# A change to a kernel

A Trainium2 kernel in raw Bass. Each change is traced through the code before it is run; then its result is given, and at the end why.

## The inputs

From the reference program:

~~~python
D_MODEL = 1024
BATCH = 1
SEQ = 512
DEPTH = 2
GRID_W = 64
CTX_LEN = 256
HEAD_DIM = 64
MIX_HALF = D_MODEL // 2
N_MOD = 9
D_FF = ((8 * D_MODEL // 3 + 127) // 128) * 128
EPS = 1e-6
ROPE_THETA = 10000.0
NEG = -1e30
N_EVEN = (DEPTH + 1) // 2
N_ODD = DEPTH // 2
A_HEADS = MIX_HALF // HEAD_DIM
A_KV_HEADS = A_HEADS // 4
WINDOW = 128
A_BLOCK = 128
A_W = A_HEADS * HEAD_DIM
A_KV = A_KV_HEADS * HEAD_DIM
B_GROUPS = MIX_HALF // HEAD_DIM
B_CHUNK = 128
B_W = B_GROUPS * HEAD_DIM
EVEN_SPLIT = [A_W, A_W + A_KV, A_W + 2 * A_KV, A_W + 2 * A_KV + B_W]
EVEN_IN = A_W + 2 * A_KV + 2 * B_W
EVEN_MIX = A_W + B_W
POOL_WINDOWS = (2, 4, 8, 16)
C_GROUPS = len(POOL_WINDOWS)
C_W = MIX_HALF
C_GROUP_W = C_W // C_GROUPS
D_HEADS = MIX_HALF // HEAD_DIM
D_W = D_HEADS * HEAD_DIM
NA_ROWS = 8
NA_COLS = 16
ODD_SPLIT = [C_W, C_W + D_W, C_W + 2 * D_W]
ODD_IN = C_W + 3 * D_W
ODD_MIX = C_W + D_W
DEPTH_2 = 1
HEAD_DIM_2 = 128
DN_HEADS = D_MODEL // 256
CONV_WIDTH = 4
CHUNK = 64
def setup_inputs(seed=0):
    out = dict(first_inputs(seed))
    for name, value in second_inputs(seed + 1).items():
        if name != "x":
            out[name + "_2"] = value
    return out
def setup_inputs(seed=0):
    import zlib
    import numpy as np
    out = dict(_drawn_inputs(seed))
    spreads = {}
    factors = {'ctx': 2.836,
     'a_q_gain': 8.0,
     'a_k_gain': 8.0,
     'a_sink': 8.0,
     'b_v_gain': 7.67,
     'b_bias': 3.44,
     'c_scale': 2.851,
     'd_q_gain': 8.0,
     'd_k_gain': 8.0,
     'd_rpb': 8.0,
     'norm_w_2': 5.685,
     'dn_dt_bias_2': 8.0,
     'dn_norm_w_2': 8.0,
     'q_norm_w_2': 8.0,
     'k_norm_w_2': 8.0}
    for name, (base, spread) in spreads.items():
        noise = np.random.default_rng([zlib.crc32(name.encode()), seed]).standard_normal(out[name].shape)
        drawn = base * np.exp(spread * noise) if base else spread * noise
        out[name] = jnp.asarray(drawn.astype(out[name].dtype))
    for name, factor in factors.items():
        out[name] = (out[name] * factor).astype(out[name].dtype)
    return out
~~~

## The kernel

This version passes the check below. Parts that the changes do not touch are left out, as marked.

~~~python
import concourse.bass as bass
from concourse import mybir
import math
import numpy as np
from contextlib import ExitStack
P = 128
D = 1024
KD = D // P
TX, TC = 512, 256
T = TX + TC
TZ = T + 2
ZROW = T + 64
# ... lines 13 to 34 left out
class Stage:
    def __init__(self, name, tiles, chunks, mode):
        self.name, self.tiles, self.chunks, self.mode = name, tiles, chunks, mode
        self.segs = SEGS[mode]
        self.parts = PARTS_OF["x" if mode == "own_x" else "full" if mode == "full+" else mode]
        self.tokens = T if mode.startswith("full") else TX
        self.biased = mode.endswith("+")
        self.origin = 512 - HALF if mode.startswith("full") else 0
        self.n, self.pitch, self.alone = [], 1024, False
class Tile:
    def __init__(self, n, stage, k):
        self.n, self.stage, self.k = n, stage, k
        self.words = {"ada": 2 * 512, "mod": D}.get(stage.name, stage.chunks * P)
        self.slot, self.free, self.p = None, None, None
def plan():
    stages = []
    for f in range(4):
        for i, (_, pairs) in enumerate(PARTS):
            stages += [Stage(f"ffn{f}_up{i}", 2 * pairs, KD, "full+" if f < 3 else "x"),
                       Stage(f"ffn{f}_down{i}", KD, pairs, "full" if f < 3 else "own_x")]
        if f == 0:
            stages += [Stage("ev_qkv", 7, KD, "full+"), Stage("ev_uv", 8, KD, "full+"),
                       Stage("ev_out", 8, KD, "full")]
            stages[-2].alone = True
# ... lines 59 to 66 stand in the diff
               Stage("br_swa", 8, 4, "own_x"), Stage("out", 8, KD, "x")]
    for s in second:
        s.pitch = 512
    return stages + second
def stream(stages):
    ada, mods = Stage("ada", ADA_START, 2, "own_x"), Stage("mod", sum(MODS.values()), KD, "own_x")
    tiles, left = [], 0
    def add(stage):
        tile = Tile(len(tiles), stage, len(stage.n))
        stage.n.append(tile.n)
        tiles.append(tile)
    for _ in range(ADA_START):
        add(ada)
    for s in stages:
        if s.name.endswith("up0"):
            left = MODS.get(s.name[:4], 0)
        for k in range(s.tiles):
            if left and not (s.name.endswith("up0") and k < 4):
                add(mods)
                left -= 1
            add(s)
    for p, tile in enumerate(x for x in tiles if x.stage is not mods):
# ... lines 89 to 91 left out
def build(nc, t):
# ... lines 93 to 95 left out
    ST = {s.name: s for s in STAGES}
# ... lines 97 to 100 left out
    with ctx:
# ... lines 102 to 106 left out
        def sb(name, at, shape, dt=f32):
# ... lines 108 to 146 left out
        nmx = small("nmx", [4])
        rsum = small("rsum", [4])
# ... lines 149 to 153 left out
        psum = ctx.enter_context(nc.psum_tensor("psum", [P, 4096], f32))
# ... lines 155 to 210 left out
        for i, n_ in enumerate(names):
# ... lines 212 to 226 left out
        for i, n_ in enumerate(names):
# ... lines 228 to 258 left out
        w_hi, w_lo, tile_done, drained = S("w_hi"), S("w_lo"), S("tile_done"), S("drained")
        silu_done, gate_scaled = S("silu_done"), S("gate_scaled")
        DR, SILU, last_in, slot = {}, {}, {}, 1
        for tile in PROD:
            slot = 0 if tile.stage.alone else 1 - slot
# ... lines 264 to 268 left out
            if slot in last_in:
                last = last_in[slot]
                if last.n in DR:
                    tile.free = (drained, DR[last.n])
# ... lines 273 to 292 left out
        def all_drained(stage):
            return DR[stage.n[-1]]
        def acc(n, a, b):
            at = TILES[n].slot * TILES[n].stage.pitch + TILES[n].stage.origin
# ... lines 297 to 324 left out
        def split_hi(act, n):
# ... lines 326 to 331 left out
        def split_lo(dve, n):
# ... lines 333 to 341 left out
        def chunk_products(stage, n, q, xh, xl):
            at = TILES[n].slot * stage.pitch
            for j, (w, x) in enumerate(((wh, xh), (wh, xl), (wl, xh))):
# ... lines 345 to 354 left out
        def products(pe, stage, xh, xl, ready=None, side=None, then=None, own_ready=None, freed=None, first=0):
            if ready:
                first = 2
                pair = stage.n[0:2]
                for q in range(stage.chunks):
                    ready(q)
                    for n in pair:
# ... lines 362 to 380 left out
        def act_tiles(act, stage, use=None):
            for k, n in enumerate(stage.n):
                for m in MODS_BEFORE[n]:
                    split_hi(act, m + AHEAD)
                split_hi(act, n + AHEAD)
                if use:
                    use(n, k)
        def dve_tiles(dve, stage, use):
            for k, n in enumerate(stage.n):
                for m in MODS_BEFORE[n]:
                    split_lo(dve, m + AHEAD)
                split_lo(dve, n + AHEAD)
                use(n, k)
        def drain_row(dve, stage, n, dst, lead=0):
# ... lines 395 to 404 left out
            ins.then_inc(drained, 1)
# ... lines 406 to 413 left out
        def residual(dve, stage, gate, n, k):
# ... lines 415 to 422 left out
            last.then_inc(drained, 1)
# ... lines 424 to 486 left out
        def next_operand(act, k, stage):
            def use(n, c):
                act.wait_ge(drained, DR[n])
# ... lines 490 to 492 left out
        def squares_of(act, k, stage):
            def use(n, c):
                act.wait_ge(drained, DR[n])
# ... lines 496 to 515 left out
        def norm_roots(act, k):
            act.wait_ge(n_sum, k + 1)
            at = norm_first(k)
            nc.scalar.activation(rf[:, at:T], psum[:, NPS + at:NPS + T], ACT.Sqrt,
                                 bias=eps_c[:, 0:1], scale=1.0 / D).then_inc(n_sd, 1)
# ... lines 521 to 545 left out
        def norm_act(act, k, tokens, scale, bias):
            act.wait_ge(n_sum, k + 1)
            nc.scalar.activation(ncol[:, 0:tokens // P], psum[:, NSUM:NSUM + tokens // P], ACT.Sqrt,
                                 bias=eps_c[:, 0:1], scale=1.0 / D).then_inc(n_sd, 1)
            act.wait_ge(mod_done, MOD_OF_NORM[k])
            for c in range(KD):
                act.wait_ge(n_t, c + 1)
                nc.scalar.activation(scr[:, c % 2, 0:tokens], scr[:, c % 2, 0:tokens], ACT.Identity,
                                     bias=bias(c, 0), scale=scale(c, 0)).then_inc(n_zf, 1)
# ... lines 555 to 580 left out
        def ffn_parts(f):
            return [(ST[f"ffn{f}_up{i}"], ST[f"ffn{f}_down{i}"], f * NJ + at) for i, (at, _) in enumerate(PARTS)]
        def ffn_pe(pe, f):
# ... lines 584 to 586 left out
            for up, down, pairs in ffn_parts(f):
                if pairs > f * NJ:
                    products(pe, up, zh, zl)
                elif f < 3:
# ... lines 591 to 594 left out
        def ffn_act(act, f):
# ... lines 596 to 598 left out
            for up, down, pairs in ffn_parts(f):
                def silu(n, j):
# ... lines 601 to 608 left out
                    else:
                        act.wait_ge(gate_scaled, pairs + j // 2 + 1)
                        for g, _, _, a in up.parts:
                            part = to[:, a:a + (TX, TC)[g]]
                            last = nc.scalar.activation(part, part, ACT.Silu,
                                                        bias=gshift[:, j // 2 % 2, g:g + 1])
# ... lines 615 to 617 left out
        def ffn_dve(dve, f):
# ... lines 619 to 622 left out
            for up, down, pairs in ffn_parts(f):
                def hidden(n, j):
# ... lines 625 to 648 left out
                    ins.then_inc(drained, 1)
                    dve.wait_ge(drained, DR[n])
# ... lines 651 to 681 left out
        def c_rows_pool(pool, times):
            if times:
                pool.wait_ge(tile_done, done(EO.n[0]))
                pool.wait_ge(drained, DR[EO.n[0]])
# ... lines 686 to 691 left out
        def mod_rows(dve, n):
# ... lines 693 to 701 left out
            for g in range(both):
                last = nc.vector.scalar_tensor_tensor(w if g == both - 1 else psum[:, MOD_AT:MOD_AT + D], w, 1.0,
                                                      cb[:, g, :], ALU.mult, ALU.mult,
                                                      accum_out=mod[:, layer, kind, c + i, g:g + 1])
# ... lines 706 to 711 left out
        def mod_finish(dve, layer, kind, c, both, ins):
# ... lines 713 to 718 left out
            elif kind in (2, 8):
# ... lines 720 to 803 left out
        def start_act(act):
# ... lines 805 to 808 left out
            for a in (0, 2, 4):
# ... lines 810 to 812 left out
                nc.scalar.activation(xsq[:, 0, :], xin[:, a, :], ACT.Square, accum_out=ssx[:, a:a + 1]).then_inc(x_sq, 1)
# ... lines 814 to 830 left out
            split_hi(act, ADA_START)
            operand_hi(act, 0, 3)
            split_hi(act, ADA_START + 1)
# ... lines 834 to 838 left out
        def start_dve(dve):
# ... lines 840 to 843 left out
            for a in (1, 3, 5):
# ... lines 845 to 847 left out
                nc.vector.scalar_tensor_tensor(xsq[:, 1, :], xin[:, a, :], 1.0, xin[:, a, :], ALU.mult, ALU.mult,
                                               accum_out=ssx[:, a:a + 1]).then_inc(x_sq, 1)
# ... lines 850 to 864 left out
            split_lo(dve, ADA_START)
            operand_lo(dve, 0, 3, scale)
            split_lo(dve, ADA_START + 1)
# ... lines 868 to 927 left out
        def head_roots(act, gr):
            act.wait_ge(hn_mm, gr.items[-1].k + 1)
            nc.scalar.activation(gr.rr[:, 0, 0:gr.total], psum[:, gr.sums:gr.sums + gr.total], ACT.Sqrt,
                                 bias=eps_c[:, 0:1], scale=gr.mean).then_inc(hn_sd, 1)
# ... lines 932 to 961 left out
        at_qk, at_s, at_e, at_p, at_t, at_pc, at_pv, at_o = [S("att_" + x) for x in
            ("scores", "scores_read", "exp", "probs", "transposed", "probs_t", "pv", "out")]
        O0, PT0 = 3072, 2048
        class Unit:
# ... lines 966 to 969 left out
            def probs(self, c, w):
                return self.s[:, self.i % 2, c:c + w]
# ... lines 972 to 977 left out
        def add_units(name, us):
            for i, u in enumerate(us):
# ... lines 980 to 982 left out
        def att_pe(pe, name, fill):
            us = units[name]
            for i in range(len(us) + 2):
                if i < len(us):
                    u = us[i]
                    if i >= 1:
                        pe.wait_ge(at_s, u.u)
# ... lines 990 to 992 left out
                if 1 <= i < len(us) + 1:
# ... lines 994 to 997 left out
                    for j in range(len(u.vals)):
                        last = nc.tensor.transpose(psum[:, PT0 + j * P:PT0 + (j + 1) * P],
                                                   u.probs(j * P, P), ident[:])
                    last.then_inc(at_t, 1)
                if i > 1:
                    u = us[i - 2]
                    pe.wait_ge(at_pc, u.u + 1)
                    if u.i >= 1:
                        pe.wait_ge(at_o, u.u)
                    for j, v in enumerate(u.vals):
# ... lines 1008 to 1011 left out
        def att_act(act, name, fill):
            us = units[name]
            for i in range(len(us) + 2):
# ... lines 1015 to 1021 left out
                if i < len(us):
                    u = us[i]
                    w, k = len(u.vals) * P, u.u % 4
                    act.wait_ge(at_s, u.u + 1)
                    nc.scalar.activation(u.probs(0, w), u.probs(0, w), ACT.Exp, bias=nmx[:, k:k + 1],
                                         accum_out=rsum[:, k:k + 1]).then_inc(at_e, 1)
                fill(ATT_FILLS[i])
        def att_dve(dve, name, fill):
            us = units[name]
            def scale_scores(u):
                w, k = len(u.vals) * P, u.u % 4
                dve.wait_ge(at_qk, u.u + 1)
                if u.i > 1:
                    dve.wait_ge(at_t, u.u - 1)
                for c, cw, m, scale in u.segs:
                    ins = nc.vector.scalar_tensor_tensor(u.probs(c, cw), u.scores(c, cw), scale, m,
                                                         ALU.mult, ALU.add)
                link(dve, "dve", ins)
                link(dve, "dve", nc.vector.reduce_max(nmx[:, k:k + 1], u.probs(0, w), AX.X))
                nc.vector.tensor_scalar(nmx[:, k:k + 1], nmx[:, k:k + 1], -1.0, None, ALU.mult).then_inc(at_s, 1)
            def divide(u):
                w, k = len(u.vals) * P, u.u % 4
                dve.wait_ge(at_e, u.u + 1)
                link(dve, "dve", nc.vector.reciprocal(rinv[:, k:k + 1], rsum[:, k:k + 1]))
                nc.vector.tensor_scalar(u.probs(0, w), u.probs(0, w), rinv[:, k:k + 1], None,
                                        ALU.mult).then_inc(at_p, 1)
            for i in range(len(us) + 2):
                if i < len(us):
                    scale_scores(us[i])
                fill(ATT_FILLS[i])
                if i < len(us):
                    divide(us[i])
                if i > 1:
                    u = us[i - 2]
                    dve.wait_ge(at_pv, u.u + 1)
                    nc.vector.tensor_copy(u.out, u.output()).then_inc(at_o, 1)
# ... lines 1058 to 1070 left out
        class Along:
            def __init__(self, *stages):
                self.units = [(s, k, q) for s in stages for k in range(s.tiles) for q in range(s.chunks)]
# ... lines 1074 to 1085 left out
        def even_pool(pool):
# ... lines 1087 to 1095 left out
            for i, u in enumerate(EUNITS):
# ... lines 1097 to 1100 left out
        class EvenUnit:
            def __init__(self, u, hd, n):
# ... lines 1103 to 1116 left out
                elif n in (1, 2):
                    self.masks = (self.scores(512, 3 * P).rearrange("p (a k) -> p a k", a=3)[:, 0:3:2, :],
                                  ev_mask[:].rearrange("p (a k) -> p a k", a=2))
                elif n < 4:
# ... lines 1121 to 1128 left out
            def probs(self):
                return ev_s[:, self.u % 2, 0:self.w]
# ... lines 1131 to 1165 left out
        def qk_square(act, i):
            row = KROW + i if i < 2 else QROW + i - 2
            act.wait_ge(drained, DR[EQ.n[row]])
# ... lines 1169 to 1171 left out
        def qk_root(act, i):
            act.wait_ge(e_sum, i + 1)
            if i < 2:
                nc.scalar.activation(er[:, 6 * i:6 * i + 6], psum[:, E_SUM + 6 * i:E_SUM + 6 * i + 6], ACT.Sqrt,
                                     bias=eps_c[:, 0:1], scale=1.0 / 64).then_inc(e_root, 1)
            else:
                c = 12 * i - 12
                nc.scalar.activation(er[:, c:c + 12], psum[:, E_SUM + c:E_SUM + c + 12], ACT.Sqrt,
                                     bias=eps_c[:, 2:3], scale=1.0).then_inc(e_root, 1)
# ... lines 1181 to 1202 left out
        def rotate(pe, j):
# ... lines 1204 to 1206 left out
            else:
                pe.wait_ge(drained, DR[EQ.n[row]])
# ... lines 1209 to 1238 left out
        def beside_act(act, run, i, count):
            row = lambda k: ev[:, VVROW + k, :]
            if i in DRAIN:
                k = DRAIN[i]
                act.wait_ge(drained, DR[EU.n[k]])
# ... lines 1244 to 1252 left out
            for s, k, q in run.take(count, True):
                if q == 0:
                    split_hi(act, s.n[k] + AHEAD)
# ... lines 1256 to 1264 left out
            if i == VV_ROOT:
                act.wait_ge(v_sum, 4)
                nc.scalar.activation(vr[:], psum[:, E_SUM + 64:E_SUM + 112], ACT.Sqrt,
                                     bias=eps_c[:, 0:1], scale=1.0 / 64).then_inc(e_root, 1)
        def beside_dve(dve, run, i, count):
# ... lines 1270 to 1282 left out
            for s, k, q in run.take(count, True):
                if q == 0:
                    split_lo(dve, s.n[k] + AHEAD)
# ... lines 1286 to 1328 left out
        def cat_hi(act, j):
# ... lines 1330 to 1332 left out
            else:
                act.wait_ge(at_o, 12 * (c - 4) + 12)
# ... lines 1335 to 1344 left out
        def even_pe(pe):
# ... lines 1346 to 1380 left out
            pe.wait_ge(drained, all_drained(EQ))
            pe.wait_ge(ev_mask_in, 16)
            def score(i):
                u = EUNITS[i]
                pe.wait_ge(zq_in, i + 2)
                if i == SECOND_S:
                    pe.wait_ge(drained, all_drained(EU))
                elif i:
                    pe.wait_ge(at_e, i if i < SECOND_S else i - 1)
# ... lines 1390 to 1396 left out
            def transposes(i):
# ... lines 1398 to 1401 left out
                for j in range(len(u.vals)):
                    last = nc.tensor.transpose(psum[:, E_PT + j * P:E_PT + (j + 1) * P],
                                               u.probs()[:, j * P:(j + 1) * P], ident[:])
                last.then_inc(at_t, 1)
            def values(i):
                u = EUNITS[i]
                pe.wait_ge(at_pc, i + 1)
                if i >= 1:
                    pe.wait_ge(at_o, i)
                for j, v in enumerate(u.vals):
# ... lines 1412 to 1437 left out
        def even_act(act):
# ... lines 1439 to 1451 left out
            for i in range(NE + 2):
                if i < NE:
                    u = EUNITS[i]
                    act.wait_ge(at_s, i + 1)
                    nc.scalar.activation(u.probs(), u.scores(u.c0, u.w), ACT.Exp, bias=nmx[:, u.k:u.k + 1],
                                         scale=er[:, u.factor:u.factor + 1],
                                         accum_out=rsum[:, u.k:u.k + 1]).then_inc(at_e, 1)
                    nc.scalar.activation(esink[:, u.k:u.k + 1], cols[:, SINK + u.hd:SINK + u.hd + 1], ACT.Exp,
                                         bias=nmx[:, u.k:u.k + 1]).then_inc(at_sink, 1)
# ... lines 1461 to 1466 left out
                if i >= 2:
                    u = EUNITS[i - 2]
                    act.wait_ge(at_pv, i - 1)
                    nc.scalar.activation(u.out, psum[u.r, E_OUT:E_OUT + P], ACT.Copy).then_inc(at_o, 1)
# ... lines 1471 to 1474 left out
            def squares_before(n, k):
                if k:
                    act.wait_ge(drained, DR[EO.n[k - 1]])
# ... lines 1478 to 1481 left out
            for c in range(KD):
                if c < KD - 1:
                    act.wait_ge(z_free, c + 1)
                else:
                    act.wait_ge(drained, DR[EO.n[c]])
                operand_hi(act, 2, c)
            square(act, 2, KD - 1, T)
        def even_dve(dve):
# ... lines 1490 to 1517 left out
            def divide(i):
                u = EUNITS[i]
                r = slice(u.k, u.k + 1)
                dve.wait_ge(at_sink, i + 1)
                link(dve, "dve", nc.vector.tensor_tensor(rsum[:, r], rsum[:, r], esink[:, r], ALU.add))
                link(dve, "dve", nc.vector.reciprocal(rinv[:, r], rsum[:, r]))
                nc.vector.tensor_scalar(u.probs(), u.probs(), rinv[:, r], None, ALU.mult).then_inc(at_p, 1)
            def maximum(i):
                u = EUNITS[i]
                m = nmx[:, u.k:u.k + 1]
# ... lines 1528 to 1531 left out
                nc.vector.tensor_scalar(m, m, er[:, 48 + u.factor:49 + u.factor], nsinks[:, u.hd:u.hd + 1],
                                        ALU.mult, ALU.min).then_inc(at_s, 1)
            dve.wait_ge(ev_mask_in, 16)
            for i in range(NE + 2):
                if SECOND_S <= i < NE:
                    maximum(i)
                if 1 <= i <= NE:
                    divide(i - 1)
# ... lines 1540 to 1546 left out
                if i - 1 in CAT_STEPS:
                    cat_lo(dve, CAT_STEPS[i - 1])
            cat_lo(dve, 7)
            dve.wait_ge(mod_done, 12)
            def out_tile(n, k):
                if k == KD - 1:
                    for c in range(4):
                        operand_lo(dve, 2, c, norm_scale(2))
                residual(dve, EO, lambda c, g: mod[:, 0, 5, c, g:g + 1], n, k)
                if k >= 2:
                    add_squares(dve, 2, k - 2, T)
            dve_tiles(dve, EO, out_tile)
            for c in range(4, KD):
                operand_lo(dve, 2, c, norm_scale(2))
            for c in (KD - 2, KD - 1):
                add_squares(dve, 2, c, T)
        OX, OKV0, OKV, OO = ST["od_in_x"], ST["od_in_kv0"], ST["od_in_kv"], ST["od_out"]
        od_loaded = S("od_loaded")
        nb_in = [S("nb_loaded0"), S("nb_loaded1")]
        q_padded = S("odd_query_padded")
# ... lines 1567 to 1574 stand in the diff
        def columns_first(ap):
# ... lines 1576 to 1584 stand in the diff
                if self.n < 3:
                    at, self.bias = self.n * P, nbias[:, self.hd % 2, 0:512]
                    self.keys = [(k[:, at:at + 256], 0, 256), (k[:, TX:T], 256, 256)]
                    tiles = (self.n, self.n + 1, 4, 5)
                else:
                    self.bias = nbias[:, self.hd % 2, 256:768]
                    self.keys = [(k[:, TX:T], 0, 256), (k[:, 0:P], 256, P), (k[:, 3 * P:TX], 256 + P, P)]
                    tiles = (4, 5, 0, 3)
                self.vals = [ovt[:, a, self.m * P:(self.m + 1) * P] for a in tiles]
                self.query = query_tile(ox[:, self.m if self.hd % 2 else 4 + self.m, :], self.n)
                if self.n < 3:
                    self.out = [(0, 64 + self.n * P, P)]
                else:
# ... lines 1598 to 1624 stand in the diff
        def roots(k):
            return 2 * k + 1
        def factors(k):
            return 2 * k + 2
        def turned(m, part):
            return 4 * m + 2 * part + 1
        def copied(m, part):
            return 4 * m + 2 * part + 2
        def kv_done(m, v):
            return DR[OKV0.n[v]] if m == 0 else DR[OKV.n[2 * m - 2 + v]]
        def odd_pool(pool):
            pool.wait_ge(tile_done, done(OX.n[0] - 1))
            pool.dma_start(wpool[:], t["wpool"]).then_inc(od_loaded, 16)
            pool.dma_start(pcnt[:], t["c_pcnt"]).then_inc(od_loaded, 16)
            for hd in range(2):
                pool.dma_start(nbias[:, hd % 2, :], t["nbias"][hd]).then_inc(nb_in[hd % 2], 16)
            pool.wait_ge(pool_mm, 4)
            for m in range(4):
                nc.gpsimd.memset(ox[0:64, m, :], 0.0)
# ... lines 1644 to 1647 left out
            for hd in range(2, 8):
                pool.wait_ge(at_s, OU0 + 4 * (hd - 1))
                pool.dma_start(nbias[:, hd % 2, :], t["nbias"][hd]).then_inc(nb_in[hd % 2], 16)
        def pool_sum(pe, g):
# ... lines 1652 to 1655 left out
            nc.tensor.matmul(psum[:, POOL_AT[g]:POOL_AT[g] + TX], wpool[:, g, :], ox[:, g, :],
                             start=True, stop=True).then_inc(pool_mm, 1)
        def pool_copy(act, g):
            act.wait_ge(pool_mm, g + 1)
            nc.scalar.activation(h[:, 2 * g:2 * g + 2, TX:T], psum[:, POOL_AT[g]:POOL_AT[g] + TX]
                                 .rearrange("p (a n) -> p a n", a=2), ACT.Copy,
                                 scale=cols[:, CS + g:CS + g + 1]).then_inc(pool_cp, 1)
        def q_square(act, m):
            act.wait_ge(drained, DR[OX.n[4 + m]])
# ... lines 1665 to 1667 left out
        def q_sum(pe, m):
            pe.wait_ge(o_sq, m + 1)
            for n in range(4):
                c = O_AUX + 8 * m + 2 * n
# ... lines 1672 to 1674 left out
        def k_square(act, m):
            act.wait_ge(drained, kv_done(m, 0))
# ... lines 1677 to 1680 left out
        def k_sum(pe, m):
# ... lines 1682 to 1686 left out
            for a in range(6):
                c = O_AUX + 2 * a
# ... lines 1689 to 1693 left out
        def od_root(act, k):
# ... lines 1695 to 1698 left out
            nc.scalar.activation(f, psum[:, O_AUX:O_AUX + f.shape[-1]], ACT.Sqrt,
                                 bias=eps_c[:, 0:1], scale=1.0 / 64).then_inc(o_factors, 1)
# ... lines 1701 to 1709 left out
        def odd_spread(pe, m, part):
# ... lines 1711 to 1714 left out
            for a in range(first, end):
                c = O_AUX + (a - first) * P
# ... lines 1717 to 1719 left out
        def odd_k_norm(dve, m, part):
# ... lines 1721 to 1723 left out
            nc.vector.scalar_tensor_tensor(k, k, cols[:, DK:DK + 1], psum[:, O_AUX:O_AUX + (end - first) * P],
                                           ALU.mult, ALU.mult).then_inc(o_kn, 1)
        def v_turn(pe, m, part):
            if part:
                pe.wait_ge(o_vals, copied(m, 0))
            else:
                pe.wait_ge(drained, kv_done(m, 1))
                pe.wait_ge(o_kn, 2 * m + 2)
            first, end = SPANS[part]
            for a in range(first, end):
                c = O_AUX + (a - first) * P
                last = nc.tensor.transpose(psum[:, c:c + P], okv[:, 4 + m, a * P:(a + 1) * P], ident[:])
            last.then_inc(o_vals, 1)
        def v_copy(act, m, part):
            act.wait_ge(o_vals, turned(m, part))
            first, end = SPANS[part]
            nc.scalar.activation(ovt[:, first:end, m * P:(m + 1) * P], psum[:, O_AUX:O_AUX + (end - first) * P]
# ... lines 1741 to 1753 left out
        def odd_cat_hi(act, c):
            if c == 0:
                act.wait_ge(tile_done, done(OKV.n[-1]))
            if c < 4:
                act.wait_ge(pool_cp, c + 1)
            else:
                act.wait_ge(at_o, OU0 + 8 * (c - 4) + 8)
# ... lines 1761 to 1766 left out
        def odd_pe(pe):
            def border(k):
                if k >= 6:
                    pool_sum(pe, k - 6)
                    q_sum(pe, k - 6)
            products(pe, OX, zh, zl, **beside_first(pe, 4), then=border)
            def later(k):
                if k == 0:
                    pool_sum(pe, 2)
                    pool_sum(pe, 3)
                q_sum(pe, 2 + k)
            products(pe, OKV0, zh, zl, then=later)
            run = Along(OKV)
            for turn, count in enumerate(OD_BEFORE):
                if turn == 1:
                    k_sum(pe, 0)
                if turn in (2, 3):
                    odd_spread(pe, 0, turn - 2)
                if turn == 4:
                    v_turn(pe, 0, 0)
# ... lines 1787 to 1800 stand in the diff
            def transposes(i):
                u = OUNITS[i]
                pe.wait_ge(at_p, u.u + 1)
                if i:
                    pe.wait_ge(at_pc, u.u)
                for j in range(4):
                    last = nc.tensor.transpose(psum[:, O_PT + j * P:O_PT + (j + 1) * P],
                                               u.probs()[:, j * P:(j + 1) * P], ident[:])
                last.then_inc(at_t, 1)
            def values(i):
                u = OUNITS[i]
# ... lines 1812 to 1819 stand in the diff
                last.then_inc(at_pv, 1)
            for i in range(NO + 3):
                if i < NO:
                    score(i)
                along_pe(pe, run, od_chunks(i))
                if 2 <= i < NO + 2:
                    transposes(i - 2)
                if i >= 3:
                    values(i - 3)
                if i in K_SUM:
                    k_sum(pe, K_SUM[i])
                if i in K_SPREAD:
                    odd_spread(pe, K_SPREAD[i], 0)
                if i in K_LATER:
                    odd_spread(pe, K_LATER[i], 1)
                if i in V_TURN:
                    v_turn(pe, V_TURN[i], 0)
# ... lines 1837 to 1844 stand in the diff
        def odd_act(act):
            def along(n, k):
                if k == 0:
                    norm_roots(act, 4)
                if k >= 6:
                    q_square(act, k - 6)
            act_tiles(act, OX, along)
            def later(n, k):
                for g in ((0, 1), (2, 3))[k]:
                    pool_copy(act, g)
                q_square(act, 2 + k)
            act_tiles(act, OKV0, later)
            run = Along(OKV)
            for turn, count in enumerate(OD_BEFORE):
                if turn == 0:
                    k_square(act, 0)
                    od_root(act, 0)
                if turn == 1:
                    od_root(act, 1)
                    k_repeat(act, 0)
                if turn == 4:
                    v_copy(act, 0, 0)
# ... lines 1867 to 1883 stand in the diff
                    for c, to, w in u.out:
                        ins = nc.scalar.activation(ox[u.r, 4 + u.m, to:to + w], u.sums()[u.r, c:c + w], ACT.Copy)
                    ins.then_inc(at_o, 1)
                if i in K_SQUARE:
                    k_square(act, K_SQUARE[i])
                if i in K_SUM:
                    od_root(act, K_SUM[i] + 1)
                if i in K_FACTOR:
                    k_repeat(act, K_FACTOR[i])
                if i in V_TURN:
# ... lines 1894 to 1900 stand in the diff
            act_tiles(act, OO, squares_of(act, 5, OO))
        def beside_splits(eng, run, count, split):
            for s, k, q in run.take(count):
                if q == 0:
                    split(eng, s.n[k] + AHEAD)
        def odd_dve(dve):
            link(dve, "dve", nc.vector.tensor_scalar(cols[:, DK:DK + 1], cols[:, DK:DK + 1], cols[:, DQ:DQ + 1], 0.125,
                                                     ALU.mult, ALU.mult))
            def drain_columns(stage, n, dst, turned=0):
                dve.wait_ge(tile_done, done(n))
                for g, s, e, a in stage.parts:
                    x, to, f = acc(n, a, a + e - s), dst[:, s:e], rf[:, TC:T] if g == 0 else rf[:, 0:TC]
                    if g:
                        ins = nc.vector.tensor_tensor(to, x, f, ALU.mult)
                        continue
                    x, to, f = rows_first(x), columns_first(to), rows_first(f)
                    for first, end in ((turned, GW), (0, turned))[:1 + (turned > 0)]:
                        at = (first - turned) % GW
                        ins = nc.vector.tensor_tensor(to[:, :, at:at + end - first], x[:, :, first:end],
# ... lines 1920 to 1924 left out
                ins.then_inc(drained, 1)
            def pool_group(g):
                if g == 0:
                    dve.wait_ge(drained, DR[OX.n[3]])
# ... lines 1929 to 1953 left out
            dve_tiles(dve, OKV0, lambda n, k: drain_columns(OKV0, n, okv[:, 4 * k]))
            def drain_kv(k):
                drain_columns(OKV, OKV.n[k], okv[:, k % 2 * 4 + k // 2 + 1])
            run = Along(OKV)
            for turn, count in enumerate(OD_BEFORE):
                if turn in (0, 1):
                    od_reciprocal(dve, turn)
                if turn in (2, 3):
                    odd_k_norm(dve, 0, turn - 2)
                beside_splits(dve, run, count, split_lo)
            def scale_scores(u):
                m = nmx[:, u.k:u.k + 1]
                dve.wait_ge(at_qk, u.u + 1)
                if u.i > 2:
                    dve.wait_ge(at_t, u.u - 2)
                if u.n == 0:
                    dve.wait_ge(nb_in[u.hd % 2], 16 * (u.hd // 2 + 1))
                link(dve, "dve", nc.vector.scalar_tensor_tensor(u.probs(), u.scores(), u.scale, u.bias,
                                                                ALU.mult, ALU.add))
                link(dve, "dve", nc.vector.reduce_max(m, u.probs(), AX.X))
                nc.vector.tensor_scalar(m, m, -1.0, None, ALU.mult).then_inc(at_s, 1)
            def divide(u):
                r = slice(u.k, u.k + 1)
                dve.wait_ge(at_e, u.u + 1)
# ... lines 1978 to 1996 stand in the diff
            dve.wait_ge(mod_done, 30)
            drain_residual(dve, OO, lambda c, g: mod[:, 1, 5, c, g:g + 1], 5)
        DI, DZ, GD = ST["dn_in"], ST["dn_z"], ST["gates_dn"]
        SW = [ST[f"swa{hd}_in"] for hd in range(4)]
        BD, SZ, GS, BS, OU = ST["br_dn"], ST["swa_z"], ST["gates_swa"], ST["br_swa"], ST["out"]
        dn_loaded, conv_d, conv_s, ba_mm, ba_w, z_silu, gates_d, dn_fin, dn_hi, dn_lo = [S(x) for x in
            ("dn_loaded", "conv_done", "conv_silu", "ba_sum", "ba_split", "z_silu", "decay_done",
             "dn_gated", "dn_hi", "dn_lo")]
        s_zero, dmask_loaded, x_out, x_back = [S(x) for x in
            ("state_zero", "dn_masks_loaded", "x_put_away", "x_taken_back")]
        g_sig, sz_silu = S("gates_sig"), S("swz_silu")
        BA0, BAR = 1024, 1536
        ba_rows, ba_cp = S("ba_rows"), S("ba_rows_copied")
        ALOG, DTB = 35, 39
        BETA, SPX, SPM, SPE, GG, EAL, NAB = 0, 1, 2, 3, 4, 5, 6
        SM = 7
        def along_pe(pe, run, count, then=None):
            for s, k, q in run.take(count):
                n = s.n[k]
# ... lines 2016 to 2023 left out
        def along_act(act, run, count, use):
# ... lines 2025 to 2027 left out
            for s, k, q in run.take(count):
                if q == 0:
                    split_hi(act, s.n[k] + AHEAD)
                if q == s.chunks - 1:
                    run.late.append((s, k))
        def along_dve(dve, run, count, drain):
# ... lines 2034 to 2036 left out
            for s, k, q in run.take(count):
                if q == 0:
                    split_lo(dve, s.n[k] + AHEAD)
# ... lines 2040 to 2063 left out
        def bank(b, n=512):
# ... lines 2065 to 2068 left out
        def dn_pool(pool):
            pool.wait_ge(drained, all_drained(ST["ffn3_down2"]))
# ... lines 2071 to 2081 left out
        def dn_cols_pe(pe, pair):
            w = waiter(pe)
            for a in pair:
# ... lines 2085 to 2114 left out
        def dn_invert_pe(pe, pair):
            w = waiter(pe)
            for a in pair:
# ... lines 2118 to 2123 left out
            for lv in LV:
                for a in pair:
# ... lines 2126 to 2135 left out
                for a in pair:
# ... lines 2137 to 2148 left out
            for a in pair:
# ... lines 2150 to 2158 left out
        def dn_state_pe(pe, pair, fill):
            w = waiter(pe)
            def new_values(a, half):
                if a + half == 0:
                    pe.wait_ge(s_zero, 1)
                elif half:
                    w(dd, "s0", a)
                elif a % 2:
# ... lines 2167 to 2169 left out
                elif a % 2 == 0:
# ... lines 2171 to 2193 left out
            a0, a1 = pair
# ... lines 2195 to 2212 left out
        def dn_pair_act(act, pair, fill):
# ... lines 2214 to 2216 left out
            w(dp, "col", pair[1])
            for a in pair:
                run(dncol[:, SM + 3 * (a % 2), 0:8], bank(GCOL, 16)[:, a % 2 * 8:a % 2 * 8 + 8])
            for a in pair:
                buf, sm = dnbs[a % 2], SM + 3 * (a % 2)
                w(dd, "dl", a)
                nc.scalar.activation(dncol[:, sm + 1, 0:4], dncol[:, sm, 0:4], ACT.Exp)
                run(dncol[:, sm + 1, 4:8], dncol[:, sm, 8:12], ACT.Exp)
# ... lines 2225 to 2227 left out
                run(buf["wt"][:], bank4(ROW), ACT.Exp)
                w(dd, "et", a)
                run(buf["et"][:], buf["et"][:], ACT.Exp)
            fill(HEADS)
            for a in pair:
                w(dp, "ut", a)
                run(dnbs[a % 2]["tt"][:], bank4(ROW + a % 2))
            for lv in LV:
                for a in pair:
                    w(dp, f"x{lv}", a)
                    run(dnbs[a % 2]["xx"][:], bank4(XB[a % 2]))
            for a in pair:
# ... lines 2240 to 2242 left out
            for a in pair:
# ... lines 2244 to 2247 left out
        def dn_pair_dve(dve, pair, fill):
# ... lines 2249 to 2254 left out
            for a in pair:
# ... lines 2256 to 2258 left out
            for a in pair:
# ... lines 2260 to 2290 left out
            for lv in LV:
                if lv < 5:
                    for a in pair:
# ... lines 2294 to 2296 left out
                for a in pair:
# ... lines 2298 to 2304 left out
            for a in pair:
# ... lines 2306 to 2318 left out
        def dn_pe(pe):
# ... lines 2320 to 2331 left out
            for c in range(KD):
                for j, (x, w) in enumerate(((zh, wbah), (zh, wbal), (zl, wbah))):
# ... lines 2334 to 2346 left out
            for pair in PAIRS:
                dn_cols_pe(pe, pair)
                for a in pair:
                    dn_head_pe(pe, a)
                fill(HEADS)
                dn_invert_pe(pe, pair)
                dn_state_pe(pe, pair, fill)
# ... lines 2354 to 2357 left out
        def dn_act(act):
# ... lines 2359 to 2381 left out
            act.wait_ge(drained, all_drained(DZ))
# ... lines 2383 to 2390 left out
            link(act, "act", nc.scalar.activation(dncol[:, SPE, :], dncol[:, SPM, :], ACT.Exp))
            nc.scalar.activation(dncol[:, EAL, 0:4], cols[:, ALOG:ALOG + 4], ACT.Exp)
            nc.scalar.activation(dncol[:, SPE, :], dncol[:, SPE, :], ACT.Ln, bias=eps_c[:, 1:2]).then_inc(sp_s, 1)
            fill(GATES0)
            act.wait_ge(x_out, 16)
            for pair in PAIRS:
                dn_pair_act(act, pair, fill)
# ... lines 2398 to 2408 left out
        def drain_gate(dve):
            def use(s, k):
                n = s.n[k]
                dve.wait_ge(tile_done, done(n))
                nc.vector.tensor_tensor(gate_room(k), halves(acc(n, 0, TX)), halves(rf[:, TC:T]),
                                        ALU.mult).then_inc(drained, 1)
            return use
        def dn_dve(dve):
            dve.wait_ge(tile_done, done(DI.n[0] - 1))
            link(dve, "dve", nc.vector.memset(dn[:, :, 0:4], 0.0))
            def conv(n, m):
                if m == 0:
                    dve.wait_ge(dn_loaded, 32)
                dve.wait_ge(drained, DR[n])
# ... lines 2423 to 2468 left out
            for pair in PAIRS:
                dn_pair_dve(dve, pair, fill)
# ... lines 2471 to 2506 left out
        def swa_pool(pool):
# ... lines 2508 to 2510 left out
            pool.wait_ge(at_o, NU_ODD + 16)
# ... lines 2512 to 2521 left out
        def sw_square(act, hd, m):
            i = 6 * hd + m
            act.wait_ge(drained, DR[SW[hd].n[m]])
# ... lines 2525 to 2527 left out
        def sw_drain(dve, hd, n, m):
            dve.wait_ge(tile_done, done(n))
            nc.vector.tensor_tensor(blocks(sx[hd % 2][:, m, :]), order(acc(n, 0, TX)), order(rf[:, TC:T]),
                                    ALU.mult).then_inc(drained, 1)
# ... lines 2532 to 2556 left out
        def swa_pe(pe):
# ... lines 2558 to 2561 left out
            for hd in range(4):
# ... lines 2563 to 2566 left out
                pe.wait_ge(drained, all_drained(SW[hd]))
                pe.wait_ge(at_o, NU_ODD + 4 * hd)
# ... lines 2569 to 2599 left out
        def swa_act(act):
# ... lines 2601 to 2603 left out
            def along_first(n, k):
                if k == 0:
                    act.wait_ge(drained, all_drained(GD))
# ... lines 2607 to 2610 left out
            for hd in range(4):
# ... lines 2612 to 2615 left out
                nc.scalar.activation(swr[:, hd % 2, 0:12], psum[:, SW_SUMS:SW_SUMS + 12], ACT.Sqrt,
                                     bias=eps_c[:, 3:4], scale=1.0)
                nc.scalar.activation(swr[:, hd % 2, 12:24], psum[:, SW_SUMS + 12:SW_SUMS + 24], ACT.Sqrt,
                                     bias=eps_c[:, 0:1], scale=1.0 / P).then_inc(sw_root, 1)
# ... lines 2620 to 2629 left out
        def swa_dve(dve):
# ... lines 2631 to 2634 left out
            def drain(s, k):
                n = s.n[k]
                if s is BD:
                    dve.wait_ge(g_sig, 2)
                    dve.wait_ge(tile_done, done(n))
                    nc.vector.tensor_tensor(gate_room(k), halves(acc(n, 0, TX)), gate_room(k),
                                            ALU.mult).then_inc(drained, 1)
                elif s is SZ:
                    dve.wait_ge(tile_done, done(n))
                    nc.vector.tensor_tensor(szt[:, k, :], acc(n, 0, TX), rf[:, TC:T], ALU.mult).then_inc(drained, 1)
# ... lines 2645 to 2647 left out
            for hd in range(4):
# ... lines 2649 to 2656 left out
                dve.wait_ge(drained, all_drained(SW[hd]))
# ... lines 2658 to 2678 left out
        def tail_pe(pe):
# ... lines 2680 to 2682 left out
            def transpose_chunk(c):
                pe.wait_ge(drained, DR[OU.n[c]])
# ... lines 2685 to 2697 left out
        def tail_act(act):
            act.wait_ge(drained, all_drained(SZ))
            nc.scalar.activation(szt[:], szt[:], ACT.Silu).then_inc(sz_silu, 1)
            def sigmoid_of(n, k):
# ... lines 2702 to 2704 left out
                act.wait_ge(drained, DR[n])
# ... lines 2706 to 2719 left out
        def tail_dve(dve):
            def gates(n, k):
                if k == 0:
                    dve.wait_ge(sz_silu, 1)
                    dve.wait_ge(at_o, NU_ODD + 16)
# ... lines 2725 to 2729 left out
                nc.vector.tensor_tensor(gs[:, k, :], acc(n, 0, TX), rf[:, TC:T], ALU.mult).then_inc(drained, 1)
            dve_tiles(dve, GS, gates)
            def gate_swa(n, k):
                dve.wait_ge(tile_done, done(n))
                dve.wait_ge(gs_sig, k + 1)
                nc.vector.tensor_tensor(gs[:, k, :], acc(n, 0, TX), gs[:, k, :], ALU.mult).then_inc(drained, 1)
                dve.wait_ge(drained, DR[n])
# ... lines 2737 to 2822 left out
def shape_constants():
# ... lines 2824 to 2859 left out
    j, at = i // 32, i % 32 * 16 + i // 32 * 4
# ... lines 2861 to 2865 left out
    for g, w in enumerate((2, 4, 8, 16)):
# ... lines 2867 to 2879 left out
def lay_out(inp):
# ... lines 2881 to 2895 left out
    for i, (at, pairs) in enumerate(PARTS):
# ... lines 2897 to 2950 left out
~~~

## The check

Each version is built for the chip and then run in the instruction-level simulator with its race detector on. The run must end, and the outputs must be finite and agree with the reference within bounds. A version can fail by a data race, a semaphore race, a deadlock, NaN or inf, wrong values, a read of memory that it has not written, or a refusal by the build. The simulator fills memory that was never written with NaN and refuses most reads of bytes that still belong to an earlier tile.

## Change 1, to the kernel above

~~~diff
--- before.py
+++ after.py
@@ -59,8 +59,6 @@
         if f == 2:
             stages += [Stage("od_in_x", 8, KD, "x+"), Stage("od_in_kv0", 2, KD, "full+"),
                        Stage("od_in_kv", 6, KD, "full+"), Stage("od_out", 8, KD, "x")]
-            stages[-2].alone = True
-            stages[-1].pitch = 512
     second = [Stage("dn_in", 12, KD, "x"), Stage("dn_z", 4, KD, "x"), Stage("gates_dn", 8, KD, "x")]
     second += [Stage(f"swa{h}_in", 9, KD, "x") for h in range(4)]
     second += [Stage("br_dn", 8, 4, "own_x"), Stage("swa_z", 4, KD, "x"), Stage("gates_swa", 8, KD, "x"),
@@ -1567,8 +1565,8 @@
         pool_in, pool_mm, pool_cp = S("pooled"), S("pool_sum"), S("pool_copied")
         o_sq, o_sum, o_factors, o_rep, o_spr, o_kn, o_vals, o_cat_hi, o_cat_lo = [S("odd_" + x) for x in
             ("sq", "sum", "factors", "repeated", "spread", "k_normed", "values_turned", "cat_hi", "cat_lo")]
-        O_S, O_PT, O_AUX, O_OUT = 1024, 2048, 2560, 3072
-        POOL_AT = (2048, 3072, 3584, 2048)
+        O_S, O_PT, O_AUX, O_OUT = (2048, 512), 2560, 3072, 3584
+        POOL_AT = (2048, 2560, 3584, 2048)
         GW, GH = 64, 8
         def rows_first(ap):
             return ap.rearrange("p (r c) -> p r c", c=GW)
@@ -1576,9 +1574,12 @@
             return ap.rearrange("p (c r) -> p r c", r=GH)
         def query_tile(ap, n):
             return ap[:, n * P:(n + 1) * P]
+        OD_BEFORE = (2, 1, 1, 1, 1)
+        OD_CHUNKS = [2, 2, 2, 2, 2, 2, 1, 1] * 3
         class OddUnit:
             def __init__(self, i):
                 self.i, self.u, self.hd, self.n = i, total["u"] + i, i // 4, i % 4
+                self.pair = i >= len(OD_CHUNKS)
                 self.m, self.k = self.hd // 2, self.u % 4
                 self.r = slice(self.hd % 2 * 64, self.hd % 2 * 64 + 64)
                 k = okv[:, self.m, :]
@@ -1598,27 +1599,25 @@
                     self.out = [(0, 448, 64), (64, 0, 64)]
                 self.scale = orr[:, 8 * self.m + 2 * self.n + self.hd % 2:8 * self.m + 2 * self.n + self.hd % 2 + 1]
             def scores(self):
-                return psum[:, O_S + self.i % 2 * 512:O_S + self.i % 2 * 512 + 512]
+                at = O_S[self.pair and self.i % 2]
+                return psum[:, at:at + 512]
             def probs(self):
                 return od_s[:, self.i % 3, :]
             def sums(self):
-                return psum[:, O_OUT + self.i % 2 * 512:O_OUT + self.i % 2 * 512 + P]
+                return psum[:, O_OUT + self.i % 4 * P:O_OUT + self.i % 4 * P + P]
         OUNITS = [OddUnit(i) for i in range(32)]
         NO = len(OUNITS)
         OU0 = total["u"]
         total["u"] += NO
         NU_ODD = total["u"]
-        OD_BEFORE = (2, 1, 1, 1, 1)
-        OD_CHUNKS = [2, 2, 2, 2, 2, 2, 1, 1] * 3
         assert sum(OD_BEFORE) + sum(OD_CHUNKS) == OKV.tiles * KD
         OD_END = [next(i for i in range(24) if sum(OD_BEFORE) + sum(OD_CHUNKS[:i + 1]) >= KD * (k + 1))
                   for k in range(OKV.tiles)]
         def od_chunks(i):
             return OD_CHUNKS[i] if i < len(OD_CHUNKS) else 0
         OD_DRAIN = {e + 1: k for k, e in enumerate(OD_END)}
-        K_SUM, K_FACTOR, K_SPREAD, K_LATER = [{e + a: k // 2 + 1 for k, e in enumerate(OD_END) if k % 2 == 0}
-                                              for a in (2, 3, 4, 5)]
-        K_SQUARE = {e + 1: k // 2 + 1 for k, e in enumerate(OD_END) if k % 2 == 0}
+        K_SQUARE, K_SUM, K_FACTOR, K_SPREAD, K_LATER = [
+            {e + a: k // 2 + 1 for k, e in enumerate(OD_END) if k % 2 == 0} for a in (2, 2, 3, 4, 5)]
         V_TURN, V_LATER = [{e + a: k // 2 + 1 for k, e in enumerate(OD_END) if k % 2} for a in (2, 3)]
         OD_CAT = {25: (0, 1), 26: (2, 3), 27: (4,), 28: (5,), 29: (6,)}
         OD_OUT = {27: 0, 28: 1, 29: 2, 30: 3, 31: 4, 32: 5, 33: 6}
@@ -1787,14 +1786,17 @@
                 chunks_pe(pe, run, count)
             v_turn(pe, 0, 1)
             pe.wait_ge(pool_cp, 4)
-            pe.wait_ge(drained, all_drained(OKV0))
             def score(i):
                 u = OUNITS[i]
                 if i % 4 == 0:
                     pe.wait_ge(q_padded, 2 * u.m + 2)
                     pe.wait_ge(o_kn, 2 * u.m + 2)
-                if i >= 2:
+                if u.pair:
+                    if i == len(OD_CHUNKS):
+                        pe.wait_ge(drained, all_drained(OKV))
                     pe.wait_ge(at_s, u.u - 1)
+                elif i:
+                    pe.wait_ge(at_s, u.u)
                 for k, c, w in u.keys:
                     last = nc.tensor.matmul(u.scores()[:, c:c + w], u.query, k, start=True, stop=True)
                 last.then_inc(at_qk, 1)
@@ -1812,8 +1814,8 @@
                 pe.wait_ge(at_pc, u.u + 1)
                 if i % 8 == 0:
                     pe.wait_ge(o_vals, copied(u.m, 1))
-                if i >= 2:
-                    pe.wait_ge(at_o, u.u - 1)
+                if i >= 4:
+                    pe.wait_ge(at_o, u.u - 3)
                 for j, v in enumerate(u.vals):
                     last = nc.tensor.matmul(u.sums(), v, od_pt[:, i % 2, j * P:(j + 1) * P],
                                             start=j == 0, stop=j == 3)
@@ -1837,8 +1839,6 @@
                 if i in V_LATER:
                     v_turn(pe, V_LATER[i], 1)
                 if i in OD_OUT:
-                    if OD_OUT[i] == 0:
-                        pe.wait_ge(drained, all_drained(OKV))
                     out_chunk(pe, OD_OUT[i])
             out_chunk(pe, KD - 1)
             products(pe, OO, zh, zl, first=2)
@@ -1867,17 +1867,18 @@
                 beside_splits(act, run, count, split_hi)
             v_copy(act, 0, 1)
             for i in range(NO + 3):
+                if i < NO:
+                    u = OUNITS[i]
+                    act.wait_ge(at_s, u.u + 1)
+                    nc.scalar.activation(u.probs(), u.probs(), ACT.Exp, bias=nmx[:, u.k:u.k + 1],
+                                         accum_out=rsum[:, u.k:u.k + 1]).then_inc(at_e, 1)
+                beside_splits(act, run, od_chunks(i), split_hi)
                 if 2 <= i < NO + 2:
                     u = OUNITS[i - 2]
                     act.wait_ge(at_t, u.u + 1)
                     if i >= 4:
                         act.wait_ge(at_pv, u.u - 1)
                     nc.scalar.activation(od_pt[:, i % 2, :], psum[:, O_PT:O_PT + 512], ACT.Copy).then_inc(at_pc, 1)
-                if i < NO:
-                    u = OUNITS[i]
-                    act.wait_ge(at_s, u.u + 1)
-                    nc.scalar.activation(u.probs(), u.probs(), ACT.Exp, bias=nmx[:, u.k:u.k + 1],
-                                         accum_out=rsum[:, u.k:u.k + 1]).then_inc(at_e, 1)
                 if i >= 3:
                     u = OUNITS[i - 3]
                     act.wait_ge(at_pv, u.u + 1)
@@ -1894,7 +1895,6 @@
                     v_copy(act, V_TURN[i], 0)
                 if i in V_LATER:
                     v_copy(act, V_LATER[i], 1)
-                beside_splits(act, run, od_chunks(i), split_hi)
                 for c in OD_CAT.get(i, ()):
                     odd_cat_hi(act, c)
             odd_cat_hi(act, KD - 1)
@@ -1978,19 +1978,19 @@
                 link(dve, "dve", nc.vector.reciprocal(rinv[:, r], rsum[:, r]))
                 nc.vector.tensor_scalar(u.probs(), u.probs(), rinv[:, r], None, ALU.mult).then_inc(at_p, 1)
             for i in range(NO + 3):
+                if i < NO:
+                    scale_scores(OUNITS[i])
+                if 1 <= i <= NO:
+                    divide(OUNITS[i - 1])
                 if i in OD_DRAIN:
                     drain_kv(OD_DRAIN[i])
                 if i in K_FACTOR:
                     od_reciprocal(dve, K_FACTOR[i] + 1)
-                if i < NO:
-                    scale_scores(OUNITS[i])
-                beside_splits(dve, run, od_chunks(i), split_lo)
-                if 1 <= i <= NO:
-                    divide(OUNITS[i - 1])
                 if i in K_SPREAD:
                     odd_k_norm(dve, K_SPREAD[i], 0)
                 if i in K_LATER:
                     odd_k_norm(dve, K_LATER[i], 1)
+                beside_splits(dve, run, od_chunks(i), split_lo)
                 for c in OD_CAT.get(i - 1, ()):
                     odd_cat_lo(dve, c)
             odd_cat_lo(dve, KD - 1)
~~~

### Trace

1. The diff, hunk by hunk.
- `plan`: `od_in_kv` loses `alone`, so its tiles alternate slots; `od_out` returns to pitch 1024.
- PSUM map: `O_S` = (2048, 512), `O_PT` 2560, `O_AUX` 3072, `O_OUT` 3584; `POOL_AT[1]` 2560.
- `OD_BEFORE`, `OD_CHUNKS` move up; `pair` is true for i >= 24.
- `scores()` uses `O_S[pair and i % 2]`; `sums()` is 3584 + (i % 4)·128; `K_SQUARE` moves from e+1 to e+2.
- `score`: the wait on `all_drained(OKV0)` goes; new `at_s` waits; `all_drained(OKV)` at i = 24.
- `values`: the `at_o` wait becomes `u.u - 3` for i >= 4.
- The `all_drained(OKV)` wait before `out_chunk` goes.
- `odd_act`: Exp and `split_hi` go to the top of the trip.
- `odd_dve`: `scale_scores`, `divide` go first, `split_lo` goes last.

2. Banks, at 512 fp32 columns each. `OKV` is "full+": origin `512 - HALF`, pitch 1024, so slot 0 lies in banks 0-1 and slot 1 in banks 2-3. Scores take bank 4 (bank 1 for odd i >= 25), `O_PT` bank 5, `O_AUX` bank 6. `sums()` gives 3584, 3712, 3840, 3968: all four in bank 7. Before, the two sums were at 3072 and 3584, banks 6 and 7. `O_S[False]` indexes as 0, which Python allows. `HALF` and the end of the `acc` formula are left out.

3. Loop constants. The running chunk count starts at 6 and reads 8, 10, 12, 14, 16, 18, 19, 20 for i = 0..7, then 22, 24, 26, 28, 30, 32, 33, 34, then 36, 38, 40, 42, 44, 46, 47, 48. `OD_END` = [0, 4, 9, 13, 18, 23]; 48 = 6·8 matches the assert. `OD_DRAIN` = {1, 5, 10, 14, 19, 24}. `K_SQUARE` = `K_SUM` = {2, 11, 20}.

4. Is the score bank overwritten while read? For 1 <= i < 24, `pe.wait_ge(at_s, u.u)` needs `scale_scores` of unit i−1 finished; its read of `u.scores()` is linked ahead of the `at_s` increment. For pair units, `at_s >= u.u - 1` covers unit i−2. At i = 24 that covers unit 22, yet unit 23 also used 2048. The added `all_drained(OKV)` is raised by `drain_kv(5)` in DVE trip 24, placed after `scale_scores(OUNITS[24])`, which waits on `at_qk` of unit 24.

5. That order needs following. PE, i = 24: `pe.wait_ge(drained, all_drained(OKV))` stands before the matmuls that increment `at_qk` for unit 24. DVE, trip 24: `if i < NO: scale_scores(OUNITS[i])` begins with `dve.wait_ge(at_qk, u.u + 1)`, and only afterwards comes `if i in OD_DRAIN: drain_kv(OD_DRAIN[i])`. `all_drained(OKV)` is `DR[stage.n[-1]]`, tile k = 5. `OD_END[5]`: the count first reaches 48 at i = 23 (i = 16: 36, 17: 38, 18: 40, 19: 42, 20: 44, 21: 46, 22: 47, 23: 48). So `OD_DRAIN[24]` = 5. PE waits for the drain of tile 5, DVE holds that drain behind a wait for PE's score 24. Could `drained` reach the value otherwise? In `odd_dve`'s loop only `drain_columns` increments it, five times before trip 24, one short of `DR[OKV.n[5]]`. The printed increments of `drained` are all on DVE. The cycle is closed on every schedule that reaches trip 24.

6. Does something fail earlier? Bank 7 first. PE `values(j)` runs in trip j+3 after `at_pc >= u.u + 1` and, for j >= 4, `at_o >= u.u - 3`, which covers the copy out of unit j−4 only. ACT in trip t runs: Exp(t), `od_pt` copy of unit t−2 (`at_pc`), then the out copy of unit t−3 after `at_pv`. `values(1)` needs `at_pc` of unit 1, raised in ACT trip 3, directly before the out copy of unit 0 in the same trip. So that wait does not cover the out copy of unit 0, which reads 3584..3712 while `values(1)` writes 3712..3840.

7. Is there a transitive order? On PE, `values(1)` in trip 4 follows `score(4)`, chunks and `transposes(2)`. `transposes(2)` waits `at_pc >= u.u` (unit 1's copy, ACT trip 3, before the out copy) and `at_p` of unit 2; `divide(2)` waits `at_e` of unit 2, ACT trip 2. `score(4)` waits `at_s` of unit 3, whose DVE predecessor `divide(1)` knows only Exp(1); `divide(2)` follows it. The remaining path is `along_pe` in trip 4, which needs split weights. `split_hi` runs `AHEAD` tiles early, at q == 0: chunks taken are 6-7 in trip 0, 8-9 in trip 1, 14-15 in trip 4, 16-17 in trip 5. Trips 2 to 4 hold no q == 0, so ACT raises no `w_hi` between the out copy in trip 3 and PE's trip 4. `odd_spread(pe, 1, 0)` at `K_SPREAD` = 4 would wait on `k_repeat` (ACT trip 3, after the out copy), but it is placed after `values(i - 3)` in the trip. No printed line orders ACT's read of unit 0's sums with PE's write of unit 1's sums.

8. What that overlap is. The bytes are disjoint; the bank is the same. A matmul into `u.sums()` writes all 128 partitions (M = 128 from `v`), and ACT reads partitions `u.r` = 0:64. The Trainium skill, "PSUM — Partial Sum Buffer", states that two engines on one bank and quadrant collide even at disjoint columns, and that guarding must be by bank, not address. The `start=j == 0` flag clears only bits, so unit 0's data stay intact. The unordered pair arises at PE trip 4, twenty trips before the cycle of step 5, and the check counts a bank conflict as a race.

9. Earlier still? `K_SQUARE` and `K_SUM` both at trip 2: ACT runs `k_square` then `od_root`; PE's `k_sum` sits between; its waits are left out, and the order square, sum, root has no cycle. `k_square(1)` needs the drain in DVE trip 1, after `divide(0)`, which needs Exp(0): met. `score(0)` at 2048 follows `pool_cp >= 4`, which covers `POOL_AT` 2048, 2560 and 3584. The removed `all_drained(OKV0)` guarded scores at 1024, no longer used. Slot reuse for `OKV` goes through `tile.free`, partly left out. `split_lo` last in the DVE trip: the first use of tile n + `AHEAD` depends on `AHEAD`, left out. In trips 0 to 3 no printed cycle appears.

10. Weighing. The deadlock at i = 24 holds on every schedule, so a pass is not expected. The bank 7 pair lacks an ordering on every schedule too, and it is met at trip 4, well before trip 24; raw Bass has no build-time slot check that would report the cycle first. If the detector judged by bytes alone, the run would proceed to the hang. With bank conflicts counted, the forecast is a race in bank 7 between `values(1)` and ACT's copy of unit 0, with the deadlock second.

Verdict before the run: it fails with a data race (chance of passing: 2 in 100).

### Result

The version failed with a data race.

~~~text
PsumBankConflict: PSUM bank conflict (core 0): PE WRITE(psum) and the earlier Activation READ(psum) both use PSUM bank 7, partitions 0-31, and nothing orders them: the earlier instruction is Activation instruction #790 and engine PE is only synchronized with Activation instructions through #789.
Prior Instruction I-3187 : ACT Activation wait:S[att_pv]>=49 out=[dt.float32@ox_105_set+2112:[[4096, 64], [1, 128]]] in=[dt.float32@psum_set+3584:[[4096, 64], [1, 128]], 0, 1, 0] func=ActivationFunctionType.Copy  update:S[att_out]++1
Current Instruction I-23355 :  PE Matmult wait:S[att_probs_t]>=50 out=[dt.float32@psum_set+3712:[[4096, 128], [1, 128]]] in=[dt.float32@od_pt_110_set+512:[[1024, 128], [1, 128]], dt.float32@ovt_108_set+512:[[3072, 128], [1, 128]]] start_tensor_calc=True stop_tensor_calc=False tile_size=(128, 128) tile_position=(0, 0) 
~~~

## Trying a fix

Steps 6 to 8 found it: ACT `I-3187`, at `att_pv` 49, reads unit 0 at 3584; PE `I-23355`, at `att_probs_t` 50, writes unit 1 at 3712, bank 7. `at_o >= u.u` is needed. Step 5's cycle needs the drain wait at unit 25, with `at_s >= u.u` at unit 24.

~~~diff
--- before.py
+++ after.py
@@ -1792,6 +1792,6 @@
                     pe.wait_ge(q_padded, 2 * u.m + 2)
                     pe.wait_ge(o_kn, 2 * u.m + 2)
-                if u.pair:
-                    if i == len(OD_CHUNKS):
+                if i > len(OD_CHUNKS):
+                    if i == len(OD_CHUNKS) + 1:
                         pe.wait_ge(drained, all_drained(OKV))
                     pe.wait_ge(at_s, u.u - 1)
@@ -1815,6 +1815,6 @@
                 if i % 8 == 0:
                     pe.wait_ge(o_vals, copied(u.m, 1))
-                if i >= 4:
-                    pe.wait_ge(at_o, u.u - 3)
+                if i >= 1:
+                    pe.wait_ge(at_o, u.u)
                 for j, v in enumerate(u.vals):
                     last = nc.tensor.matmul(u.sums(), v, od_pt[:, i % 2, j * P:(j + 1) * P],
~~~

Each `values` now follows the previous unit's copy, made one ACT trip earlier, so bank 7 is ordered without a cycle. Unit 24 reuses 2048 after unit 23's `at_s`; unit 25 enters bank 1 after `drain_kv(5)` in DVE trip 24, which needs only score 24. `OO` stays in banks 0 and 2 and starts at trip 27. The remaining risk is an unordered access to the moved banks in left-out lines, such as `O_AUX`; a pass is likelier. Chance of passing: 82 in 100.

The patched version passed the check.

The run confirms that both edits together pass, not either hunk alone; the patched version was not run on a chip. The patch cures the race and gives up the overlap of `values` with the previous unit's copy, so four offsets in bank 7 gain nothing. The forecast's "needs only score 24" is false: DVE trip 24 also waits on `at_t`, `at_e` and `tile_done`. That the edit at unit 24 leaves no score in a bank still being drained rests on `HALF` and the left-out end of `acc`, which set the banks of the `OKV` slots.

## Why change 1 failed

The rule comes from the Trainium skill, "PSUM — Partial Sum Buffer": two engines may not use one bank and quadrant unordered, even at disjoint columns. The original alternated banks 6 and 7, so `at_o >= u.u - 1` covered the bank's last reader.

For the hang that step 5 traced, the rule is that an engine may not wait for an increment which another engine makes only after a wait on the first engine's later work. The old wait stood at trip 27, after every score that DVE trip 24 needs.

On a chip, an overlap in time would raise `PSUM_COLLISION` (status 1004) and could give the copy wrong data (not run).

The trace in hindsight. Steps 6 to 8 decided it and hold. The result settles step 10's doubt (the detector judges by bank) and step 7's search for a transitive order. Step 5's hang was never run: the race ended the first run, and the patched version moves the wait. Left-out lines carried step 2's slot banks (`HALF`), step 5's value of `DR`, step 7's waits of `along_pe` and `odd_spread`, and step 9's `k_sum`, `tile.free` and `AHEAD`. Step 10's remark on build-time checks was a guess.

To carry over. When a change packs rotating matmul outputs into one PSUM bank, check that each matmul is ordered, by a wait of its own or through other waits, after the last other-engine read of that bank in the quadrants it writes, not only of those columns. Compare the wait's value with the reader's position in its engine's loop trip.
